# A change to a kernel

A Trainium2 kernel in Tile. Each change is traced through the code before it is run; then its result is given, and at the end why.

## The inputs

From the reference program:

~~~python
D_MODEL = 1024
BATCH = 1
SEQ = 1024
DEPTH = 2
DEC_BATCH = 1
DEC_SEQ = 512
PAST_LEN = 128
N_MIXERS = 2
HEAD_DIM = 64
E_MIX = D_MODEL
A_GROUPS = ((128, 1), (512, 4), (2048, 16))
N_GROUPS_A = len(A_GROUPS)
H_A = E_MIX // HEAD_DIM
BLK_A = 64
QKV_A = 3 * N_GROUPS_A * E_MIX
IN_A = QKV_A + E_MIX
H_B = E_MIX // HEAD_DIM
KV_B = 4
REP_B = H_B // KV_B
WIN_B = 128
BLK_B = 128
DQ_B = H_B * HEAD_DIM
DKV_B = KV_B * HEAD_DIM
IN_B = DQ_B + 2 * DKV_B + E_MIX
N_LAYERS_A = (DEPTH + 1) // 2
N_LAYERS_B = DEPTH // 2
DEEPNORM_ALPHA = (2.0 * DEPTH) ** 0.25
DEEPNORM_BETA = (8.0 * DEPTH) ** -0.25
LN_EPS = 1e-5
kernel_name = "hybrid_dilated_swa_gqa_encoder"
_drawn_inputs = setup_inputs
def setup_inputs(seed: int = 0) -> dict:
    key = jax.random.key(seed)
    ks = jax.random.split(key, 15)
    f32 = jnp.float32
    d_sc = D_MODEL ** -0.5
    e_sc = E_MIX ** -0.5
    return {
        "x_prompt": jax.random.normal(ks[0], (BATCH, SEQ, D_MODEL), f32),
        "x_sample": jax.random.normal(ks[1], (DEC_BATCH, DEC_SEQ, D_MODEL), f32),
        "c_prompt": jax.random.normal(ks[2], (BATCH, D_MODEL), f32),
        "c_sample": jax.random.normal(ks[3], (DEC_BATCH, D_MODEL), f32),
        "w_mod": jax.random.normal(ks[4], (DEPTH, D_MODEL, 3 * D_MODEL), f32) * (0.5 * d_sc),
        "b_mod": jax.random.normal(ks[5], (DEPTH, 3 * D_MODEL), f32) * 0.01,
        "ln_g": 1.0 + 0.02 * jax.random.normal(ks[6], (DEPTH, D_MODEL), f32),
        "ln_b": 0.02 * jax.random.normal(ks[7], (DEPTH, D_MODEL), f32),
        "w_in_a": jax.random.normal(ks[8], (N_LAYERS_A, D_MODEL, IN_A), f32) * d_sc,
        "w_out_a": jax.random.normal(ks[9], (N_LAYERS_A, E_MIX, D_MODEL), f32) * (e_sc * DEEPNORM_BETA),
        "w_in_b": jax.random.normal(ks[10], (N_LAYERS_B, D_MODEL, IN_B), f32) * d_sc,
        "w_out_b": jax.random.normal(ks[11], (N_LAYERS_B, E_MIX, D_MODEL), f32) * (e_sc * DEEPNORM_BETA),
        "sink_b": jax.random.normal(ks[12], (N_LAYERS_B, H_B), f32),
    }
def setup_inputs(seed=0):
    import zlib
    import numpy as np
    out = dict(_drawn_inputs(seed))
    spreads = {}
    factors = {'b_mod': 32.658, 'sink_b': 33.016}
    for name, (base, spread) in spreads.items():
        noise = np.random.default_rng([zlib.crc32(name.encode()), seed]).standard_normal(out[name].shape)
        drawn = base * np.exp(spread * noise) if base else spread * noise
        out[name] = __import__('jax').numpy.asarray(drawn.astype(out[name].dtype))
    for name, factor in factors.items():
        out[name] = (out[name] * factor).astype(out[name].dtype)
    return out
~~~

## The kernel

This version passes the check below. Parts that the changes do not touch are left out, as marked.

~~~python
from collections import deque
from contextlib import ExitStack
import numpy as np
import concourse.bass as bass
import concourse.tile as tile
from concourse import mybir
from concourse._compat import with_exitstack
F32 = mybir.dt.float32
F32R = mybir.dt.float32r
AF = mybir.ActivationFunctionType
ALU = mybir.AluOpType
D = 1024
NK = D // 128
NP = 8
NH = 16
DH = 64
ALPHA = 4.0 ** 0.25
EPS = 1e-5
SLOTS = 6
NSLAB = 45
EARLY = 4
HUGE = 8e30
SLOPES = [float(np.float32(2.0 ** (-8.0 * i / NH))) for i in range(1, NH + 1)]
def patterns():
    def fill(t, k, dil, reach):
        rel = np.abs(k[None, :] - t[:, None])
        return np.where((rel % dil == 0) & (rel <= reach), -8.0 * rel, -HUGE).astype(np.float32)
    out = []
    i = np.arange(128)
    for nr in (8, 4):
        for a in range(nr // 4):
            t = 4 * a + nr * i
            out.append(fill(t, np.concatenate([4 * c + nr * i for c in range(nr // 4)]), 4, 256))
            out.append(fill(t, t, 16, 1024))
    out.append(fill(i, np.arange(256) - 64, 1, 64))
    out.append(fill(i, np.arange(384) - 128, 1, 128))
    return np.ascontiguousarray(np.concatenate(out, axis=1))
P23 = {1024: 0, 512: 768}
PG1 = 1024
PB = 1280
class Slabs:
    def __init__(self, pool, n):
        self.pool, self.free, self.of, self.n = pool, deque(range(n)), {}, 0
        self.low = n
    def get(self, dtype=F32, shape=(128, 1024)):
        assert self.free, [t.name for _, t in self.of.values()]
        i = self.free.popleft()
        self.low = min(self.low, len(self.free))
        self.n += 1
        t = self.pool.tile(list(shape), dtype, tag=f"slab{i}", name=f"s{self.n}_{i}")
        self.of[id(t)] = (i, t)
        return t
    def put(self, *tiles):
        for t in tiles:
            i, _ = self.of.pop(id(t))
            self.free.append(i)
@with_exitstack
def trunk(ctx: ExitStack, tc: tile.TileContext, x_p, x_s, c_p, c_s, w_mod, b_mod, ln_g, ln_b,
          w_in_a, w_out_a, w_in_b, w_out_b, sink_b, pat_d, id_d, y_p, y_s):
    nc = tc.nc
    PSUM = bass.MemoryType.PSUM
    const = ctx.enter_context(tc.tile_pool(name="const", bufs=1))
    wk = ctx.enter_context(tc.tile_pool(name="wk", bufs=2))
    slab_pool = ctx.enter_context(tc.tile_pool(name="slabs", bufs=1))
    dram = ctx.enter_context(tc.tile_pool(name="scratch", bufs=1, space=bass.MemoryType.DRAM))
    pj = ctx.enter_context(tc.tile_pool(name="pj", bufs=2, space=PSUM))
    ps_s = ctx.enter_context(tc.tile_pool(name="ps_s", bufs=2, space=PSUM))
    ps_t = ctx.enter_context(tc.tile_pool(name="ps_t", bufs=3, space=PSUM))
    ps_o = ctx.enter_context(tc.tile_pool(name="ps_o", bufs=1, space=PSUM))
    slabs = Slabs(slab_pool, NSLAB)
    TOK = {"p": 1024, "s": 512}
    REQ = {"p": 0, "s": 1}
    x_in = {("p", 0): x_p[0], ("s", 0): x_s[0]}
    for r in "ps":
        x_in[r, 1] = dram.tile([TOK[r], D], F32, name=f"x1_{r}")
    y_out = {"p": y_p[0], "s": y_s[0]}
    g_d = {(r, l): dram.tile([NP, 128, TOK[r]], F32, name=f"g_{r}{l}") for r in "ps" for l in range(2)}
    gate_d = {(r, l): dram.tile([D], F32, name=f"gate_{r}{l}") for r in "ps" for l in range(2)}
    ident = const.tile([128, 128], F32, name="ident")
    pat = const.tile([128, 1024], F32, name="pat")
    mhalf = const.tile([128, 1], F32, name="mhalf")
    sinks = const.tile([128, NH], F32, name="sinks")
    ones = const.tile([128, 32], F32, name="ones")
    sc = const.tile([128, NK, 32], F32, name="sc")
    modT = [const.tile([128, 2, 24], F32, name=f"modT{l}") for l in range(2)]
    bT = [const.tile([128, 24], F32, name=f"bT{l}") for l in range(2)]
# ... lines 87 to 89 left out
    def slot():
        now[0] += 1
        due = [f for t, f in delayed if t <= now[0]]
        delayed[:] = [(t, f) for t, f in delayed if t > now[0]]
        for f in due:
            f()
        for q in list(queues):
            q.t += 1
            while q.left and q.done * q.slots < q.t * q.n:
                q.step()
            if not q.left:
                queues.remove(q)
    def after(n, f):
        delayed.append((now[0] + n, f))
    class Queue:
        def __init__(self, tasks, slots):
            self.left, self.n, self.slots, self.t, self.done = deque(tasks), len(tasks), slots, 0, 0
        def step(self):
            f = self.left.popleft()
            self.done += 1
            if f is not None:
                f()
    def spread(tasks, slots):
        q = Queue(tasks, slots)
        queues.append(q)
        return q
    def flush(q):
        while q.left:
            q.step()
        if q in queues:
            queues.remove(q)
    def drain():
        while delayed or queues:
            slot()
    turn = [0]
    def copy(out, in_):
        turn[0] ^= 1
        if turn[0]:
            nc.scalar.activation(out, in_, AF.Copy)
        else:
            nc.vector.tensor_copy(out, in_)
    def load_c():
        rows = slabs.get()
        crow = rows[0:16, 0:128]
        nc.sync.dma_start(crow[0:8], c_p[0].rearrange("(k p) -> k p", p=128))
        nc.sync.dma_start(crow[8:16], c_s[0].rearrange("(k p) -> k p", p=128))
        return rows
    def make_sc(rows):
        crow, th = rows[0:16, 0:128], rows[0:16, 128:256]
        nc.scalar.activation(th, crow, AF.Tanh, scale=0.5)
        nc.vector.scalar_tensor_tensor(th, th, 1.0, crow, ALU.add, ALU.mult)
        nc.vector.tensor_scalar(th, th, 0.5, None, ALU.mult)
        t = ps_t.tile([128, 512], F32, tag="t", name="t")
        nc.tensor.transpose(t[:, 0:16], th, ident[0:16, 0:16])
        nc.vector.memset(sc, 0.0)
        nc.vector.tensor_copy(sc[:, :, 0:2].rearrange("p k r -> p r k"),
                              t[:, 0:16].rearrange("p (r k) -> p r k", r=2))
    def load_b(l, rows):
        brow = rows[0:24, 256 + 128 * l:384 + 128 * l]
        nc.sync.dma_start(brow, b_mod[l].rearrange("(k p) -> k p", p=128))
        return brow
    def make_b(l, brow):
        t = ps_t.tile([128, 512], F32, tag="t", name="t")
        nc.tensor.transpose(t[:, 0:24], brow, ident[0:24, 0:24])
        nc.vector.tensor_copy(bT[l], t[:, 0:24])
        nc.vector.tensor_scalar(bT[l][:, 8:16], bT[l][:, 8:16], 1.0, None, ALU.add)
    def load_mod(l, third, k):
        t = slabs.get()
        nc.sync.dma_start(t, w_mod[l, k * 128:(k + 1) * 128, third * D:(third + 1) * D])
        return t
    def mod_mm(ts):
        a = ps_t.tile([128, 512], F32, tag="t", name="t")
# ... lines 162 to 171 left out
        m = wk.tile([128, 512], F32, tag="stg", name="modrow")
        nc.scalar.activation(m, a, AF.Copy)
        return m
    def mod_add(ts, acc, k, r, c):
        o, w = (t[:, c * 512:(c + 1) * 512] for t in (acc[r], ts[k]))
        if k:
            nc.vector.scalar_tensor_tensor(o, w, sc[:, k, r:r + 1], o, ALU.mult, ALU.add)
        else:
            nc.vector.tensor_scalar(o, w, sc[:, k, r:r + 1], None, ALU.mult)
        if (r, c) == (1, 1):
            slabs.put(ts[k])
    def mod_sum(acc):
        a = ps_t.tile([128, 512], F32, tag="t", name="t")
        for c in range(2):
            for r in range(2):
                g = 2 * c + r
                nc.tensor.matmul(a[32 * g:32 * g + 32, :], lhsT=ones, rhs=acc[r][:, c * 512:(c + 1) * 512],
                                 start=True, stop=True, tile_position=(0, 32 * g))
        slabs.put(*acc)
        m = wk.tile([128, 512], F32, tag="stg", name="modrow")
        nc.scalar.activation(m, a, AF.Copy)
        return m
    def mod_tr(l, third, m, parts=2):
        t = ps_t.tile([128, 4, 128], F32, tag="t", name="t")
        for cb in range(4):
            nc.tensor.transpose(t[:, cb, :], m[:, cb * 128:(cb + 1) * 128], ident)
        u = wk.tile([128, 4, 128], F32, tag="stg", name="modcol")
# ... lines 199 to 211 left out
    U = {}
    def u_alloc(r, l, h=None):
        if h is None:
            for part in range(2):
                for k in range(NK):
                    U[r, l, part, k] = slabs.get(F32R)
        else:
            for k in range(NK):
                U[r, l, h, k] = slabs.get(F32R, (128, 2, 512))
    def u_free(r, l, hs=range(2)):
        for h in hs:
            for k in range(NK):
                if (r, l, h, k) in U:
                    slabs.put(U.pop((r, l, h, k)))
    def u_cols(r, l, k, part, c0, n):
        if (r, l) == ("p", 0):
            t = U[r, l, part, k]
        else:
            t = U[r, l, c0 // 512, k][:, part]
            c0 %= 512
        return t[:, c0:c0 + n]
    turn2 = [0]
    def u_split(r, l, k, s, c0, n):
        hi, lo = (u_cols(r, l, k, part, c0, n) for part in range(2))
        nc.scalar.activation(hi, s, AF.Copy)
        turn2[0] ^= 1
        (nc.vector if l == 0 and turn2[0] else nc.gpsimd).tensor_tensor(lo, s, hi.bitcast(F32), ALU.subtract)
    def u_make(r, l, h, k, xs, b0=0):
        n = len(xs)
        t = ps_t.tile([128, 4, 128], F32, tag="t", name="t")
        for b in range(n):
            nc.tensor.transpose(t[:, b, :], xs[b][:, k * 128:(k + 1) * 128], ident)
        s = wk.tile([128, 512], F32, tag="stg", name="ustg")[:, :128 * n]
        m = modT[l][:, REQ[r], :]
        nc.scalar.activation(s, t[:, :n].rearrange("p b t -> p (b t)"), AF.Identity,
                             bias=m[:, k:k + 1], scale=m[:, 8 + k:9 + k])
        u_split(r, l, k, s, 512 * h + 128 * b0, 128 * n)
    def load_x(r, l, h, b0=0, n=4):
        xs = []
        for b in range(b0, b0 + n):
            t = slabs.get()
            if l == 0:
                rows = x_in[r, 0].rearrange("(m r) c -> r m c", m=128)[4 * h + b]
            else:
                rows = x_in[r, l][h * 512 + b * 128:h * 512 + b * 128 + 128, :]
            nc.sync.dma_start(t, rows)
            xs.append(t)
        return xs
    plan = []
    loads = []
    def chunk(srcs, groups, pre=None, post=None, deep=0, keep=None, how="pool"):
        plan.append((range(len(loads), len(loads) + len(srcs)), groups, pre, post, deep, keep))
        loads.extend((src, how) for src in srcs)
    raw_t, w_t, ahead = {}, {}, [0, 0]
    early, first_st = {}, {}
    def w_load():
        i = ahead[0]
        if i < len(loads):
            ahead[0] += 1
            src, _ = loads[i]
            k = src[0][2].shape[0] // 128
            t = slabs.get(F32, (128, k, D // k))
            for o, n, ap in src:
                nc.sync.dma_start(t[:, :, o:o + n], ap.rearrange("(k p) c -> p k c", p=128))
            raw_t[i] = t
    depth = [2]
    def w_fetch():
        while ahead[0] < min(ahead[1] + depth[0], len(loads)):
            w_load()
    def w_split():
        i = ahead[1]
        if i < len(loads):
            ahead[1] += 1
            t = raw_t.pop(i)
# ... lines 286 to 303 left out
    def run_plan():
        for i, (tiles, groups, pre, post, deep, keep) in enumerate(plan):
# ... lines 306 to 310 left out
            if keep is not None:
                keep.extend(ws)
            live = len(ws)
            most = 1 + deep + max(live, len(plan[i + 1][0]) if i + 1 < len(plan) else 0)
            for gi, (rows, ncol, operands, evac) in enumerate(groups):
                a = pj.tile([128, 512], F32, tag="a", name="a")[:rows, :ncol]
                per = 4 if ncol == 512 else 8
                for n, (lhsT, rhs) in enumerate(operands(ws)):
                    nc.tensor.matmul(a, lhsT=lhsT, rhs=rhs, start=(n == 0), stop=(n == 3 * NK - 1))
                    if n % per == per - 1 and n < 3 * NK - 1:
                        slot()
                        if n in (7, 15) and live + len(w_t) < most:
                            w_split()
                evac(a)
# ... lines 325 to 330 left out
    def proj(r, l, h, evac, done=None):
        def operands(ws):
            for k in range(NK):
                hi, lo = (w[:, k, :] for w in ws[0])
                u = [u_cols(r, l, k, part, 512 * h, 512) for part in range(2)]
                yield from ((hi, u[0]), (hi, u[1]), (lo, u[0]))
                if done:
                    done(k)
        return 128, 512, operands, evac
    def proj_v(r, l, c0, evac):
        def operands(ws):
            for k in range(NK):
                hi, lo = (w[:, k % 4, :] for w in ws[k // 4])
                u = [u_cols(r, l, k, part, c0, 128) for part in range(2)]
                yield from ((u[0], hi), (u[1], hi), (u[0], lo))
        return 128, 256, operands, evac
    def cols(ap):
        return [[(0, 128, ap)]]
    class Step:
        pass
    def att_a(s):
        ss = []
        nm = wk.tile([128, 2], F32, tag="nm", name="nm", bufs=4)
        s.P = []
        ts = [ps_s.tile([128, 384], F32, tag="s", name="s") for _ in range(2)]
        s.scores(ts)
        for h, t in enumerate(ts):
            p = wk.tile([128, 384], F32, tag="P", name="P", bufs=4)
            nc.vector.tensor_tensor_reduce(
                out=p[:, :s.n], in0=t[:, :s.n], in1=s.bias(h), op0=ALU.add, op1=ALU.max,
                scale=0.125, scalar=-3e38, accum_out=s.st[:, s.b, h, 0:1])
            s.P.append(p)
        nc.vector.tensor_scalar(nm, s.st[:, s.b, :, 0], -1.0, None, ALU.mult)
        for h in range(2):
            p = s.P[h]
            nc.scalar.activation(p[:, :s.n], p[:, :s.n], AF.Exp, bias=nm[:, h:h + 1],
                                 accum_out=s.st[:, s.b, h, 1:2])
    def att_b(s):
        if s.first:
            s.pair.PT = [wk.tile([128, 6, 128], F32, tag="PT", name="PT", bufs=4) for _ in range(2)]
        for h in range(2):
            t = ps_t.tile([128, 4, 128], F32, tag="t", name="t")
            pt = s.pair.PT[h][:, 0 if s.first else 3:]
            for i, (c0, n, r0, *_) in enumerate(s.keys):
                nc.tensor.transpose(t[0:r0 + n, i, :], s.P[h][:, c0 - r0:c0 + n], ident)
            i = 0
            while i < len(s.keys):
                _, n, r0, *_ = s.keys[i]
                j = i + 1
                while n == 128 and j < len(s.keys) and s.keys[j][1] == 128:
                    j += 1
                if h == 0:
                    nc.scalar.activation(pt[r0:r0 + n, i:j], t[r0:r0 + n, i:j], AF.Copy)
                else:
                    nc.vector.tensor_copy(pt[r0:r0 + n, i:j], t[r0:r0 + n, i:j])
                i = j
    def att_c(pair):
        o = ps_o.tile([128, 256], F32, tag="o", name="o")
        a, b = pair.steps
        at = {k[4]: i for i, k in enumerate(b.keys)}
        both = [(i, at[k[4]]) for i, k in enumerate(a.keys) if k[4] in at]
        ops = [(a.keys[i], slice(i, 4 + j, 3 + j - i), slice(0, 256)) for i, j in both]
        for n, s in enumerate(pair.steps):
            ops += [(k, slice(3 * n + i, 3 * n + i + 1), slice(128 * n, 128 * n + 128)) for i, k in enumerate(s.keys)
                    if i not in [x[n] for x in both]]
        fresh = [True, True]
        for m, ((_, n, r0, v, _), blocks, cs) in enumerate(ops):
            steps = range(cs.start // 128, cs.stop // 128)
            stop = not any(both or o2[2] == cs for o2 in ops[m + 1:])
            for h in range(2):
                nc.tensor.matmul(o[64 * h:64 * h + 64, cs], lhsT=v(h)[r0:r0 + n, :],
                                 rhs=pair.PT[h][r0:r0 + n, blocks, :], start=fresh[steps[0]], stop=stop)
            for x in steps:
                fresh[x] = False
        out = a.into.rearrange("p (b q) -> p b q", q=128)[:, a.b:b.b + 1:b.b - a.b]
        copy(out, o.rearrange("p (b q) -> p b q", q=128))
    class Pair:
        pass
    def pipeline(steps):
        tasks = []
        n = len(steps)
        for i, s in enumerate(steps):
            s.first = i % 2 == 0
            if s.first:
                s.pair = Pair()
                s.pair.steps = steps[i:i + 2]
            else:
                s.pair = steps[i - 1].pair
        for i in range(n + 3):
            if 2 <= i < n + 2:
                tasks.append(lambda s=steps[i - 2]: att_b(s))
            if i < n:
                tasks.append(lambda s=steps[i]: att_a(s))
            elif i < n + 2:
                tasks.append(None)
            if i >= 4 and i % 2 == 0:
                tasks.append(lambda s=steps[i - 4]: att_c(s.pair))
        return tasks + [None]
    def load_pat(c0, n, o=0):
        nc.sync.dma_start(pat[:, o:o + n], pat_d[:, c0:c0 + n])
    def bias_tile(h, c0, n, tag, bufs):
        t = wk.tile([128, n], F32, tag=tag, name=tag, bufs=bufs)
        nc.gpsimd.tensor_scalar(t, pat[:, c0:c0 + n], SLOPES[h], 1.0, ALU.mult, ALU.mult)
        return t
    class Pack:
        def __init__(self, S, names, dtype):
            per = 1024 // S
            self.tiles = [slabs.get(dtype, (128, per, S)) for _ in range(-(-len(names) // per))]
            self.a = {m: self.tiles[i // per][:, i % per] for i, m in enumerate(names)}
        def __getitem__(self, m):
            return self.a[m]
        def free(self):
            slabs.put(*self.tiles)
    ST = ["Q0", "Q1", "KK0", "KK1", "KL0", "KL1"]
    def perm(ap, S):
        return ap.rearrange("p (r m) -> p m r", m=128)
    def nat(ap, nr):
        return ap.rearrange("p (m r) -> p m r", r=nr)
    def half_view(ap, S, h, sort):
        if sort:
            return nat(ap, S // 128).rearrange("p m r -> p r m")[:, 4 * h:4 * h + 4], (
                lambda a: a.rearrange("p (r m) -> p r m", m=128))
        return ap[:, 512 * h:512 * h + 512], (lambda a: a)
    def stack_q(a, pk, S, h, sort):
        w, f = zip(*(half_view(pk[f"Q{e}"], S, h, sort) for e in range(2)))
        me = [slice(64 * e, 64 * e + 64) for e in range(2)]
        for e in range(2):
            nc.scalar.activation(w[e][me[e]], f[e](a[me[e]]), AF.Copy)
        for e in range(2):
            nc.vector.tensor_tensor(w[e][me[1 - e]], f[e](a[me[e]]), w[e][me[e]].bitcast(F32), ALU.subtract)
    def stack_k(a, pk, S, h, sort):
        w, f = zip(*(half_view(pk[f"KK{e}"], S, h, sort) for e in range(2)))
        wl, _ = zip(*(half_view(pk[f"KL{e}"], S, h, sort) for e in range(2)))
        me = [slice(64 * e, 64 * e + 64) for e in range(2)]
        for e in range(2):
            nc.scalar.activation(w[e][me[e]], f[e](a[me[e]]), AF.Copy)
        for e in range(2):
            nc.vector.tensor_tensor(wl[e][me[e]], f[e](a[me[e]]), w[e][me[e]].bitcast(F32), ALU.subtract)
        if h == S // 512 - 1:
            def double(m):
                for e in range(2):
                    nc.sync.dma_start(pk[f"{m}{e}"][me[1 - e]].bitcast(F32), pk[f"{m}{e}"][me[e]].bitcast(F32))
            after(2, lambda: double("KK"))
            after(4, lambda: double("KL"))
    def plain(a, dst, S, h, sort):
        w, f = half_view(dst, S, h, sort)
        copy(w, f(a))
    def stacked_scores(t, q, kk, kl):
        nc.tensor.matmul(t, lhsT=q, rhs=kk, start=True, stop=False)
        nc.tensor.matmul(t, lhsT=q, rhs=kl, start=False, stop=True)
    def plain_scores(t, q, k, h, q0, k0, n):
        r = slice(64 * h, 64 * h + 64)
        nc.tensor.matmul(t, lhsT=q[r, q0:q0 + 128], rhs=k[r, k0:k0 + n], start=True, stop=True)
    def silu_z(a, dst, S, h, sort):
        th = wk.tile([128, 512], F32, tag="stg", name="th")
        nc.scalar.activation(th, a, AF.Tanh, scale=0.5)
        w, f = half_view(dst, S, h, sort)
        nc.vector.scalar_tensor_tensor(w, f(th), 1.0, f(a), ALU.add, ALU.mult)
    def v_chunks(vt, v, chunks):
        t = ps_t.tile([128, 4, 128], F32, tag="t", name="t")
# ... lines 491 to 493 left out
        i = 0
        while i < len(chunks):
            s, r0, _, m = chunks[i]
            j = i + 1
            while m == 128 and j < len(chunks) and chunks[j][3] == 128 and chunks[j][0] == chunks[j - 1][0] + 1:
                j += 1
            e = chunks[j - 1][0] + 1
            copy(v[r0:r0 + m, s:e], t[r0:r0 + m, s - s0:e - s0])
            i = j
    def v1_group(st, S, h):
        def evac(a):
            if S == 512:
                st["VT"] = wk.tile([128, 512], F32, tag="stg", name="vt")
# ... lines 507 to 509 left out
            w, f = half_view(vt, S, h, True)
            copy(w, f(a))
            if h == S // 512 - 1:
                v = st["V1"].rearrange("p (s c) -> p s c", c=128)
                nb = S // 128
                ch = [(0, 64, S - 64, 64), (0, 0, 0, 64)] + [(s, 0, 128 * s - 64, 128) for s in range(1, nb)]
                parts = [[c for c in ch if c[0] // 4 == i] for i in range(nb // 4)]
                for i, c in enumerate(parts):
                    def f(c=c, last=(i == len(parts) - 1)):
                        v_chunks(vt, v, c)
                        if last and S == 1024:
                            slabs.put(vt)
                    after(3 + 2 * i, f)
        return evac
    def v23_group(st, S, b):
        def evac(a):
            if S == 512:
                copy(st["pp"].tiles[2][:, :, 128 * b:128 * b + 128], a.rearrange("p (g c) -> p g c", g=2))
            else:
                for i, m in enumerate(("V4", "V16")):
                    turn[0] ^= i
                    copy(st[m][:, 128 * b:128 * b + 128], a[:, 128 * i:128 * i + 128])
        return evac
    def steps_23(p, r, st):
        S = TOK[r]
        nb = S // 128
        out = []
        for b in (0, 4, 1, 5, 2, 6, 3, 7) if nb == 8 else range(nb):
# ... lines 538 to 541 left out
            def vv(t, i):
                return lambda h: t[:, i, 64 * h:64 * h + 64]
            if S == 1024:
                r4, a = b % 4, b // 4
                s.n = 384
                s.keys = [(0, 128, 0, vv(v4, r4), r4), (128, 128, 0, vv(v4, r4 + 4), r4 + 4),
                          (256, 128, 0, vv(v16, b), 16 + b)]
                def keys(t, r4=r4):
                    return t.rearrange("p (a r m) -> p r a m", a=2, r=4)[:, r4]
                def scores(ts, b=b, keys=keys):
                    pk = st["pk4"]
                    for h, t in enumerate(ts):
                        stacked_scores(t[:, 0:256], pk[f"Q{h}"][:, 128 * b:128 * b + 128],
                                       keys(pk[f"KK{h}"]), keys(pk[f"KL{h}"]))
                    for h, t in enumerate(ts):
                        plain_scores(t[:, 256:384], st["Q16"], st["K16"], h, 128 * b, 128 * b, 128)
                s.bias = lambda h, a=a: st["bias23"][h][:, 384 * a:384 * a + 384]
            else:
                s.n = 256
                s.keys = [(0, 128, 0, vv(v4, b), b), (128, 128, 0, vv(v16, b), 16 + b)]
                def scores(ts, b=b):
                    for i, m in enumerate(("4", "16")):
                        for h, t in enumerate(ts):
                            plain_scores(t[:, 128 * i:128 * i + 128], st["Q" + m], st["K" + m], h,
                                         128 * b, 128 * b, 128)
                s.bias = lambda h: st["bias23"][h]
            s.scores = scores
            s.into = st["O23"]
            out.append(s)
        return out
    def steps_1(p, r, st):
        S = TOK[r]
        nb = S // 128
        v = st["V1"].rearrange("p (s c) -> p s c", c=128)
        def vv(i):
            return lambda h: v[:, i, 64 * h:64 * h + 64]
        out = []
        for b in range(nb):
# ... lines 580 to 582 left out
            s.n = k1 - k0
            s.keys = []
            c = 0
            for i in (b, b + 1):
                if i == 0:
                    s.keys.append((c, 64, 0, vv(0), i))
                    c += 64
                elif i == nb:
                    s.keys.append((c, 64, 64, vv(0), i))
                    c += 64
                else:
                    s.keys.append((c, 128, 0, vv(i), i))
                    c += 128
            off = k0 - (128 * b - 64)
            s.bias = lambda h, off=off, n=s.n: st["bias1"][h][:, off:off + n]
            def scores(ts, b=b, k0=k0, n=s.n, pk=st["pk1"]):
                for h, t in enumerate(ts):
                    stacked_scores(t[:, :n], pk[f"Q{h}"][:, 128 * b:128 * b + 128],
                                   pk[f"KK{h}"][:, k0:k0 + n], pk[f"KL{h}"][:, k0:k0 + n])
            s.scores = scores
            s.into = st["O1"]
            out.append(s)
        return out
    st_d = {r: [dram.tile([TOK[r], 4], F32, name=f"st_{r}{p}") for p in range(NP)] for r in "ps"}
    f_d = {(r, l): [dram.tile([(4 if l == 0 else 2) * TOK[r] // 128, 128], F32, name=f"f_{r}{l}_{p}")
                    for p in range(NP)] for r in "ps" for l in range(2)}
    def exchange(p, r, st):
        nb = TOK[r] // 128
        nc.sync.dma_start(st_d[r][p].rearrange("(m r) s -> m r s", r=nb), st["st23"].rearrange("q b h s -> q b (h s)"))
        st["st23n"] = wk.tile([128, nb, 2, 2], F32, tag="st23n", name="st23n")
        nc.sync.dma_start(st["st23n"].rearrange("q b h s -> q b (h s)"),
                          st_d[r][p].rearrange("(b q) s -> q b s", q=128))
    def merge_tasks(p, r, l, st, use=None):
        S = TOK[r]
        nb = S // 128
        nf = 2 if l == 0 else 1
        def m1():
            a = st["st1"]
            M = wk.tile([128, nb, 2], F32, tag="M", name="M", bufs=1)
            st["dd"] = wk.tile([128, 2, nb, 2], F32, tag="dd", name="dd", bufs=1)
            if l == 0:
                other = st["st23n"][:, :, :, 0]
            else:
                other = sinks[:, 2 * p:2 * p + 2].unsqueeze(1).to_broadcast([128, nb, 2])
            nc.vector.tensor_tensor(M, a[:, :, :, 0], other, ALU.max)
            nc.vector.tensor_tensor(st["dd"][:, 0], a[:, :, :, 0], M, ALU.subtract)
            nc.vector.tensor_tensor(st["dd"][:, 1], other, M, ALU.subtract)
            nc.scalar.activation(st["dd"], st["dd"], AF.Exp)
        def m2():
            dd = st["dd"]
            t = wk.tile([128, 2, nb, 2], F32, tag="tt", name="tt", bufs=1)
# ... lines 634 to 640 left out
            f = wk.tile([128, nf, 2, nb], F32, tag="f", name="f", bufs=1)
# ... lines 642 to 645 left out
        def m3():
            n = nf * 2 * nb
            t = ps_t.tile([128, 512], F32, tag="t", name="t")
            nc.tensor.transpose(t[0:n, 0:128], st["f"].rearrange("p f h b -> p (f h b)"), ident)
            ft = wk.tile([128, 512], F32, tag="stg", name="ft")[:, 0:128]
# ... lines 651 to 659 left out
        def m4():
            F = st["F"]
            if l == 0:
                nc.gpsimd.tensor_tensor(st["O1"], st["O1"], F["F0"], ALU.mult)
                nc.vector.tensor_tensor(nat(F["F1"], nb), perm(st["O23"], S), nat(F["F1"], nb), ALU.mult)
            else:
                (nc.vector if use else nc.gpsimd).tensor_tensor(st["O1"], st["O1"], F["F0"], ALU.mult)
        def m5():
            o = st["O1"]
            if l == 0:
                nc.vector.tensor_tensor(o, o, st["F"]["F1"], ALU.add)
            nc.vector.tensor_tensor(o, o, st["Z"], ALU.mult)
            if use:
                use(o)
            nc.sync.dma_start(g_d[r, l][p], o)
            st["F"].free()
            st["OZ"].free()
        return [m1, None, None, m2, None, None, m3, None, None, None, None, m4, None, m5]
    def layer_a(r, half=None, done=None, use=None):
        S = TOK[r]
# ... lines 680 to 683 left out
        for p in range(NP):
            st = {}
            def wcols(g, t, p=p):
                c = g * 3072 + t * 1024 + p * 128
                return w[:, c:c + 128]
            def alloc23(st=st, p=p):
# ... lines 690 to 697 left out
                def bias():
                    if p == 0:
                        load_pat(P23[S], n)
                    st["bias23"] = [bias_tile(2 * p + h, 0, n, "bias", 2) for h in range(2)]
                if S == 512 and p == 0:
                    after(20, bias)
                else:
                    bias()
                st["st23"] = wk.tile([128, nb, 2, 2], F32, tag="st23", name="st23")
                st["st1"] = wk.tile([128, nb, 2, 2], F32, tag="st1", name="st1", bufs=3)
            def begin1(st=st, p=p):
                st["OZ"] = Pack(S, ["O23", "O1", "Z", "V1"], F32)
                for m in st["OZ"].a:
                    st[m] = st["OZ"][m]
                st["pk1"] = Pack(S, ST, F32R)
                if p == 0 and r == "s":
                    load_pat(PG1, 256, 768)
                st["bias1"] = [bias_tile(2 * p + h, 768, 256, "bias1", 2) for h in range(2)]
                st["q23"] = spread([None] + pipeline(steps_23(p, r, st)), 4 * SLOTS * len(halves) - 2)
            def end1(st=st, p=p):
                flush(st["q23"])
                exchange(p, r, st)
                if S == 1024:
                    st["pk4"].free()
                st["pp"].free()
                tasks = [None] + pipeline(steps_1(p, r, st)) + [st["pk1"].free] + merge_tasks(p, r, 0, st)
                if r == "p" and p == NP - 1:
                    spread(tasks[:-14] + merge_tasks(p, r, 0, st, use), 36)
                else:
                    spread(tasks, 6 * SLOTS * len(halves) - 2)
            def ev(kind, h, st=st, p=p):
                if kind == "q4":
# ... lines 730 to 746 left out
                return v1_group(st, S, h)
            early_p = r == "s" and p == 0
            if early_p:
                first_st["st"] = st
            def kinds(*seq):
                for kind, src in seq:
                    end = p == NP - 1 and kind == "z"
                    chunk(cols(src), [proj(r, 0, h, ev(kind, h), done if end and h == len(halves) - 1 else None) for h in halves],
                          pre={"V1": begin1, "q4": alloc23 if early_p else None}.get(kind),
                          post=end1 if kind == "z" else None, deep=-4 if end and r == "p" else 2 if early_p and kind[1:] in ("4", "16") else int(S == 512 and p < 4),
                          how="act" if r == "s" and (p or kind == "q4") else "pool")
            v4, v16 = wcols(1, 2), wcols(2, 2)
            seq = [("q4", wcols(1, 0)), ("k4", wcols(1, 1)), ("q16", wcols(2, 0)), ("k16", wcols(2, 1))]
# ... lines 760 to 769 left out
    def layer_b(r, half=None, done=None, use=None):
        S = TOK[r]
# ... lines 772 to 776 left out
        def alloc_kv():
            kv["k"] = Pack(S, [f"{m}{g}" for g in range(4) for m in ("KK", "KL")], F32R)
            kv["vt"] = [slabs.get() for _ in halves]
        def k_evac(c, h):
            def f(a):
                cols = slice(512 * h, 512 * h + 512)
                hi, lo = ([kv["k"][f"{m}{2 * c + e}"][:, cols] for e in range(2)] for m in ("KK", "KL"))
                me = [slice(64 * e, 64 * e + 64) for e in range(2)]
                for e in range(2):
                    for rows in (me[e], me[1 - e]):
                        nc.scalar.activation(hi[e][rows], a[me[e]], AF.Copy)
                for e in range(2):
                    for rows in (me[e], me[1 - e]):
                        nc.vector.tensor_tensor(lo[e][rows], a[me[e]], hi[e][me[e]].bitcast(F32), ALU.subtract)
            return f
        def v_at(i, g):
            t, o = kv["vt"][i // 4], (i % 4) * 256 + g * 64
            return t[:, o:o + 64]
        def v_evac(i):
            return lambda a: copy(kv["vt"][i // 4][:, (i % 4) * 256:(i % 4) * 256 + 256], a)
        for c in range(2):
            chunk(cols(w[:, 1024 + c * 128:1152 + c * 128]), [proj(r, 1, h, k_evac(c, h)) for h in halves],
                  pre=alloc_kv if c == 0 else None, how="fast" if r == "s" else "pool", deep=int(r == "s"))
        chunk([[(0, 256, w[k:k + 512, 1280:1536])] for k in (0, 512)],
              [proj_v(r, 1, 128 * i, v_evac(i)) for i in range(nb)], how="fast" if r == "s" else "pool")
        def steps(p, st):
            g = p // 2
            out = []
            for b in range(nb):
# ... lines 806 to 809 left out
                def vv(i):
                    return lambda h: v_at(i, g)
                s.keys = [(128 * (i - i0), 128, 0, vv(i), i) for i in range(i0, i1)]
                off = 128 * (i0 - (b - 1))
                s.bias = lambda h, off=off, n=s.n: st["bias"][:, h, off:off + n]
                def scores(ts, b=b, k0=128 * i0, n=s.n):
                    for h, t in enumerate(ts):
                        stacked_scores(t[:, :n], st["q"][f"Q{h}"][:, 128 * b:128 * b + 128],
                                       kv["k"][f"KK{g}"][:, k0:k0 + n], kv["k"][f"KL{g}"][:, k0:k0 + n])
                s.scores = scores
                s.into = st["O1"]
                out.append(s)
            return out
        for p in range(NP):
            st = {}
            def alloc(st=st, p=p):
                st["q"] = Pack(S, ["Q0", "Q1"], F32R)
                st["OZ"] = Pack(S, ["O1", "Z"], F32)
                st["O1"], st["Z"] = st["OZ"]["O1"], st["OZ"]["Z"]
                st["st1"] = wk.tile([128, nb, 2, 2], F32, tag="st1", name="st1", bufs=3)
                if p == 0 and r == "s":
                    load_pat(PB, 384)
                st["bias"] = wk.tile([128, 2, 384], F32, tag="bias", name="bias")
                for h in range(2):
                    nc.gpsimd.tensor_scalar(st["bias"][:, h], pat[:, 0:384], SLOPES[2 * p + h], 1.0,
                                            ALU.mult, ALU.mult)
            def begin(st=st, p=p):
                if "q" in last:
                    flush(last["q"])
                def done():
                    st["q"].free()
                    if p == NP - 1:
                        kv["k"].free()
                        slabs.put(*kv["vt"])
                tasks = [None] + pipeline(steps(p, st)) + [done]
                soon = r == "p" and p == NP - 1
                m = merge_tasks(p, r, 1, st, use if soon else None)
                n = 2 * SLOTS * len(halves)
                if soon:
                    last["q"] = spread(tasks, 22)
                    spread([None] * 23 + m, 23 + len(m))
                else:
                    last["q"] = spread(tasks, n - 1)
                    last["m"] = spread([None] * n + m, int(n + len(m)))
            chunk(cols(w[:, p * 128:p * 128 + 128]),
                  [proj(r, 1, h, (lambda a, h=h, st=st: stack_q(a, st["q"], S, h, False))) for h in halves],
                  pre=alloc)
            chunk(cols(w[:, 1536 + p * 128:1664 + p * 128]),
                  [proj(r, 1, h, (lambda a, h=h, st=st, p=p: (silu_z(a, st["Z"], S, h, False), half(p, h) if half else None)),
                        done if p == NP - 1 and h == len(halves) - 1 else None) for h in halves],
                  post=begin, deep=-4 if p == NP - 1 and r == "p" else 0)
        return last
    ROW = {}
    def load_row(name, ap):
        ROW[name] = slabs.get()
        nc.sync.dma_start(ROW[name], ap.partition_broadcast(128))
    def free_rows(*names):
        slabs.put(*(ROW.pop(n) for n in names))
    class Block:
        def __init__(self, r, l, b):
            self.r, self.l, self.b = r, l, b
            self.t = slice(128 * b, 128 * b + 128)
        def load(self, k0=0, k1=NP):
            if k0 == 0:
                self.raw = slabs.get(F32, (128, NK, 128))
            nc.sync.dma_start(self.raw[:, k0:k1], g_d[self.r, self.l][k0:k1, :, self.t].rearrange("k p t -> p k t"))
        def load_x(self):
            self.x = slabs.get()
            nc.sync.dma_start(self.x, x_in[self.r, self.l][self.t, :])
        def alloc(self):
            self.hi, self.lo = (slabs.get(F32R, (128, NK, 128)) for _ in range(2))
        def split(self, k1=NP):
            if k1 == NP:
                self.alloc()
            hi, lo, raw = self.hi[:, :k1], self.lo[:, :k1], self.raw[:, :k1]
            nc.scalar.activation(hi, raw, AF.Copy)
            nc.vector.tensor_tensor(lo, raw, hi.bitcast(F32), ALU.subtract)
            slabs.put(self.raw)
        def split_last(self, o):
            hi, lo, s = self.hi[:, NP - 1], self.lo[:, NP - 1], o[:, self.t]
            nc.scalar.activation(hi, s, AF.Copy)
            nc.vector.tensor_tensor(lo, s, hi.bitcast(F32), ALU.subtract)
        def group(self, W, c, then):
            def operands(_):
                for k in range(NK):
                    hi, lo = (w[:, k % 2, :] for w in W[4 * c + k // 2])
                    yield from ((self.hi[:, k, :], hi), (self.lo[:, k, :], hi), (self.hi[:, k, :], lo))
                if c == 1:
                    slabs.put(self.hi, self.lo)
            def evac(a):
                y = wk.tile([128, 512], F32, tag="stg", name="ystg")
                cs = slice(512 * c, 512 * c + 512)
                x = self.x[:, cs]
                if c == 0:
                    self.s6 = wk.tile([128, 2, 6], F32, tag="s6", name="s6", bufs=4)
                nc.vector.tensor_tensor(y, a, ROW["gate" + self.r][:, cs], ALU.mult)
                nc.vector.scalar_tensor_tensor(x, x, ALPHA, y, ALU.mult, ALU.add)
                nc.vector.bn_stats(self.s6[:, c], x)
                if c == 1:
                    then()
            return 128, 512, operands, evac
        def stat(self):
            P = nc.gpsimd
            self.mv = mv = wk.tile([128, 2], F32, tag="mv", name="mv", bufs=4)
            self.nm = nm = wk.tile([128, 1], F32, tag="nmr", name="nmr", bufs=4)
            nc.vector.bn_aggr(mv, self.s6)
            P.tensor_scalar(nm, mv[:, 0:1], -1.0, 1.0, ALU.mult, ALU.mult)
            P.tensor_scalar(mv[:, 1:2], mv[:, 1:2], EPS, None, ALU.add)
            P.tensor_tensor(mv[:, 1:2], mv[:, 1:2], mhalf, ALU.pow)
            P.tensor_tensor(nm, nm, mv[:, 1:2], ALU.mult)
        def norm(self, cs=slice(0, D)):
            x = self.x[:, cs]
            nc.scalar.activation(x, x, AF.Identity, bias=self.nm, scale=self.mv[:, 1:2])
        def scale(self, engine, cs=slice(0, D)):
            x = self.x[:, cs]
            engine.tensor_tensor(x, x, ROW["g"][:, cs], ALU.mult)
        def shift(self, engine, cs=slice(0, D)):
            x = self.x[:, cs]
            engine.tensor_tensor(x, x, ROW["b"][:, cs], ALU.add)
            out = y_out[self.r] if self.l else x_in[self.r, 1]
            nc.sync.dma_start(out[self.t, cs], x)
        def free(self):
            slabs.put(self.x)
        def finish(self):
            V, P = nc.vector, nc.gpsimd
            e = (V, P) if self.b % 2 else (P, V)
            keep = (self.r, self.l) == ("s", 0)
            return [self.stat, None, None, None, self.norm, None, lambda: self.scale(e[0]), None, None,
                    lambda: self.shift(e[1])] + ([] if keep else [self.free])
        def finish_last(self):
            V, P = nc.vector, nc.gpsimd
            self.stat()
            parts = [slice(0, 512), slice(512, 1024)]
            for cs in parts:
                self.norm(cs)
            for cs in parts:
                self.scale(V, cs)
                self.shift(V, cs)
            self.free()
    def out_layer(l, first, p0):
        w = (w_out_a if l == 0 else w_out_b)[0]
        W = []
        blocks = first + [Block("s", l, b) for b in (2, 3)] + [p0] + [Block("p", l, b) for b in range(1, 8)]
        n = len(blocks)
        def ahead_of(j):
            def f():
                if j + 1 < n:
                    after(2, blocks[j + 1].load_x)
                    after(5, (lambda: p0.split(NP - 1)) if blocks[j + 1] is p0 else blocks[j + 1].split)
                if j + 2 < n:
                    k = blocks[j + 2]
                    if k is p0:
                        after(6, lambda: k.load(0, NP - 1))
                        after(9, k.alloc)
                        after(11, lambda: load_row("gatep", gate_d["p", l]))
                    else:
                        after(8, k.load)
            return f
        def then(j):
            def f():
                k = blocks[j]
                if l == 1 and j == n - 1:
                    k.finish_last()
                    return
                t = k.finish()
                if j == n - 1:
                    t.append(lambda: free_rows("g", "b", "gatep"))
                if l == 0 and j == 3:
                    t += [None, lambda: u_alloc("s", 1, 0)]
                    t += [lambda c=c: u_make("s", 1, 0, c, [b.x for b in blocks[:4]]) for c in range(NK)]
                    t.append(lambda: [b.free() for b in blocks[:4]])
                t = [None] * (8 if j == 0 else 1) + t
                spread(t, len(t))
                if j == 3:
                    free_rows("gates")
            return f
        def tiles(c):
            return [[(0, 512, w[256 * i:256 * i + 256, 512 * c:512 * c + 512])] for i in range(4)]
        def begin():
            after(1, blocks[1].load_x)
            after(8, blocks[2].load)
        def second():
            ahead_of(1)()
            after(11, lambda: load_row("g", ln_g[l]))
            after(11, lambda: load_row("b", ln_b[l]))
        chunk(tiles(0), [blocks[j].group(W, 0, then(j)) for j in range(2)], pre=begin, keep=W, deep=3)
        chunk(tiles(1), [blocks[j].group(W, 1, then(j)) for j in range(2)], pre=second, keep=W, deep=-1)
# ... lines 997 to 999 left out
    with tc.manual_schedule():
        def bg_mod(l, third):
            box = {"t": []}
            tasks = [lambda: box.update(acc=[slabs.get(), slabs.get()])]
            for k in range(NK + 2):
                if k < NK:
                    tasks.append(lambda k=k: box["t"].append(load_mod(l, third, k)))
                if k > 1:
                    tasks += [lambda k=k, r=r, c=c: mod_add(box["t"], box["acc"], k - 2, r, c)
                              for r in range(2) for c in range(2)]
            return tasks + [lambda: box.update(m=mod_sum(box["acc"])), lambda: mod_tr(l, third, box["m"], 1)]
        def bg_u(l, h):
            box = {}
            tasks = [lambda: u_alloc("p", l, None if l == 0 else h)] if (l, h) != (0, 1) else []
            for b in (0, 2):
                tasks += [lambda b=b: box.update(x=load_x("p", l, h, b, 2)), None, None, None]
                tasks += [lambda k=k, b=b: u_make("p", l, h, k, box["x"], b) for k in range(NK)]
                tasks.append(lambda: slabs.put(*box["x"]))
            return tasks
        def start_bg():
            nc.sync.dma_start(sinks, sink_b[0].partition_broadcast(128))
            spread([None] * 3 + bg_mod(0, 2) + bg_mod(1, 0) + bg_mod(1, 1) + bg_mod(1, 2)
                   + bg_u(0, 0) + bg_u(0, 1), 360)
        p0 = [Block("p", l, 0) for l in range(2)]
        first = [[Block("s", l, b) for b in range(2)] for l in range(2)]
        def last_half(l):
            def f(p, h):
                if p == NP - 1 and h == 0:
                    depth[0] = 2
                    if l == 1:
                        u_free("p", l, [0])
                        w_fetch()
                    first[l][0].load()
            return f
        def last_k(l):
            a, b = first[l]
            tasks = {1: (w_split, b.load), 2: (w_split,), 4: (a.split, w_split),
                     6: (b.split, w_split, a.load_x, lambda: load_row("gates", gate_d["s", l]))}
            def f(k):
                for part in range(2):
                    if ("p", l, part, k) in U and (l == 0 or part == 1):
                        slabs.put(U.pop(("p", l, part, k)))
                for t in tasks.get(k, ()):
                    t()
            return f
# ... lines 1045 to 1053 left out
        def hook(i, f):
            tiles, groups, old, *rest = plan[i]
            plan[i] = (tiles, groups, (lambda: (f(), old() if old else None)), *rest)
# ... lines 1057 to 1061 left out
        def early_bias(tiles, m):
            box = {}
            def acc(k0):
                if k0 == 0:
                    for i in tiles:
                        box[i] = wk.tile([128, 128], F32, tag="acc", name="acc")
# ... lines 1068 to 1076 left out
            def add():
                t = ps_t.tile([128, 512], F32, tag="t", name="t")
                for n, i in enumerate(tiles):
                    nc.tensor.matmul(t[:, n:n + 1], lhsT=box[i], rhs=ones[:, 0:1], start=True, stop=True)
                c = wk.tile([128, 2], F32, tag="col", name="col")
                nc.vector.tensor_copy(c, t[:, 0:2])
                for n, i in enumerate(tiles):
                    d = first_st["st"][("Q4", "K4", "Q16", "K16")[i]]
                    nc.vector.tensor_scalar(d, d, c[:, n:n + 1], None, ALU.add)
            return [lambda k=k: acc(k) for k in range(0, NK, 2)] + [None] * 3 + [add]
        def u_scaled(k, t, m, u):
            hi, lo = u[:, 0], u[:, 1]
            nc.scalar.activation(hi, t, AF.Copy, scale=m[:, 8 + k:9 + k])
            nc.vector.scalar_tensor_tensor(lo, t, m[:, 8 + k:9 + k], hi.bitcast(F32), ALU.mult, ALU.subtract)
        def u_whole(k, t, m, u):
            hi, lo = u[:, 0], u[:, 1]
            if k % 2:
                nc.vector.tensor_scalar(t, t, m[:, 8 + k:9 + k], m[:, k:k + 1], ALU.mult, ALU.add)
                nc.vector.tensor_copy(hi, t)
                nc.vector.tensor_tensor(lo, t, hi.bitcast(F32), ALU.subtract)
            else:
                nc.scalar.activation(t, t, AF.Identity, bias=m[:, k:k + 1], scale=m[:, 8 + k:9 + k])
                nc.scalar.activation(hi, t, AF.Copy)
                nc.gpsimd.tensor_tensor(lo, t, hi.bitcast(F32), ALU.subtract)
# ... lines 1101 to 1114 left out
        for k in range(NK):
            t = ps_t.tile([128, 4, 128], F32, tag="t", name="t")
# ... lines 1117 to 1134 left out
        def whole():
            for k in range(NK):
                new.append(slabs.get(F32R, (128, 2, 512)))
                u_whole(k, xk[k], m, new[k])
            slabs.put(*xT)
        def swap():
            for k in range(NK):
                slabs.put(U["s", 0, 0, k])
                U["s", 0, 0, k] = new[k]
        def shift():
            box["m"] = mod_mm(mods[1])
# ... lines 1146 to 1155 left out
_INS = ["x_prompt", "x_sample", "c_prompt", "c_sample", "w_mod", "b_mod", "ln_g", "ln_b",
        "w_in_a", "w_out_a", "w_in_b", "w_out_b", "sink_b"]
_OUTS = [((1, 1024, 1024), "float32"), ((1, 512, 1024), "float32")]
def kernel(**inputs):
# ... lines 1160 to 1168 left out
    for name, a in host:
        arrays[f"in_{name}_dram"] = a
        args.append(nc.dram_tensor(f"in_{name}_dram", a.shape, _mybir.dt.from_np(a.dtype), kind="ExternalInput").ap())
    for i, (shape, dtype) in enumerate(_OUTS):
        dt = _mybir.dt.from_np(_np.dtype(dtype))
        args.append(nc.dram_tensor(f"out_{i}_dram", shape, dt, kind="ExternalOutput").ap())
# ... lines 1175 to 1179 left out
~~~

## The check

Each version is built for the chip and then run in the instruction-level simulator with its race detector on. The run must end, and the outputs must be finite and agree with the reference within bounds. A version can fail by a data race, a semaphore race, a deadlock, NaN or inf, wrong values, a read of memory that it has not written, or a refusal by the build. The simulator fills memory that was never written with NaN and refuses most reads of bytes that still belong to an earlier tile. Tile gives a tile its slot at its first write; tiles of one tag take their slots in the order in which the code first writes them, while other ready work may be reordered; a deadlock over slots is found when the kernel is built.

## Change 1, to the kernel above

~~~diff
--- before.py
+++ after.py
@@ -384,8 +384,18 @@
                 else:
                     nc.vector.tensor_copy(pt[r0:r0 + n, i:j], t[r0:r0 + n, i:j])
                 i = j
-    def att_c(pair):
-        o = ps_o.tile([128, 256], F32, tag="o", name="o")
+    def att_c(quad):
+        o = ps_o.tile([128, 512], F32, tag="o", name="o")
+        for at, pair in zip((0, 256), quad):
+            values(pair, o[:, at:at + 256])
+        a, b = quad[0].steps
+        if b.b == a.b + 1:
+            out = a.into[:, 128 * a.b:128 * a.b + 512]
+        else:
+            out = a.into.rearrange("p (j i q) -> p i j q", j=2, q=128)[:, a.b:a.b + 2]
+            o = o.rearrange("p (i j q) -> p i j q", i=2, j=2)
+        copy(out, o)
+    def values(pair, o):
         a, b = pair.steps
         at = {k[4]: i for i, k in enumerate(b.keys)}
         both = [(i, at[k[4]]) for i, k in enumerate(a.keys) if k[4] in at]
@@ -402,8 +412,6 @@
                                  rhs=pair.PT[h][r0:r0 + n, blocks, :], start=fresh[steps[0]], stop=stop)
             for x in steps:
                 fresh[x] = False
-        out = a.into.rearrange("p (b q) -> p b q", q=128)[:, a.b:b.b + 1:b.b - a.b]
-        copy(out, o.rearrange("p (b q) -> p b q", q=128))
     class Pair:
         pass
     def pipeline(steps):
@@ -417,14 +425,14 @@
             else:
                 s.pair = steps[i - 1].pair
         for i in range(n + 3):
+            if i >= 6 and i % 4 == 2:
+                tasks.append(lambda q=[steps[i - 6].pair, steps[i - 4].pair]: att_c(q))
             if 2 <= i < n + 2:
                 tasks.append(lambda s=steps[i - 2]: att_b(s))
             if i < n:
                 tasks.append(lambda s=steps[i]: att_a(s))
             elif i < n + 2:
                 tasks.append(None)
-            if i >= 4 and i % 2 == 0:
-                tasks.append(lambda s=steps[i - 4]: att_c(s.pair))
         return tasks + [None]
     def load_pat(c0, n, o=0):
         nc.sync.dma_start(pat[:, o:o + n], pat_d[:, c0:c0 + n])
~~~

### Trace

1. The diff, hunk by hunk.
- Hunk 1: `att_c` takes two pairs. The tile `o` (pool `ps_o`, tag "o", bufs=1) grows from [128, 256] to [128, 512] fp32. One `copy` of 512 columns goes to `a.into` through one of two views.
- Hunk 1, end: the matmul loop becomes `values(pair, o)`, called on `o[:, 0:256]` and `o[:, 256:512]`.
- Hunk 2: the per-pair `out` view and `copy` are removed.
- Hunk 3: in `pipeline`, `att_c` is queued at `i >= 6 and i % 4 == 2`, at the head of the trip, ahead of `att_b` and `att_a`. It touches the lifetime of tag "PT" (bufs=4) and the task count.

2. PSUM space. 512 × 4 B = 2048 B, one bank. PSUM tiles are padded to a bank, so the total stays pj 2 + ps_s 2 + ps_t 3 + ps_o 1 = 8 banks. Each matmul writes 128 or 256 columns inside that bank.

3. Is every pair covered? `range(n + 3)` with n = 8 runs i = 0..10. At i = 6 the quad is `steps[0].pair`, `steps[2].pair`; at i = 10 it is `steps[4].pair`, `steps[6].pair`. With n = 4, i runs 0..6 and i = 6 gives pairs 0 and 1. `q=[...]` is bound when the lambda is made, after the first loop has set `s.pair`. The `att_b` of step j is queued at i = j + 2: step 3 at i = 5, step 7 at i = 9, each before its quad. All four pairs, or both, are reached with `pair.PT` assigned.

4. Does tag "PT" run out? `att_b` makes two PT tiles when `s.first`. For n = 8: i = 2 makes tiles 1, 2; i = 4 makes 3, 4; i = 6 makes 5, 6; i = 8 makes 7, 8. At i = 6 `att_c` is now appended before `att_b(steps[4])`, so all readers of tiles 1 to 4 are in the program before tile 5 is first written. Within one pipeline the peak is four live tiles in four slots, with nothing to spare. Before the change a pipeline also reached four, from `att_b` at i = 4 until `att_c` in the same trip.

5. Do two pipelines overlap on the tag? In layer A, `end1` does `flush(st["q23"])` before it spreads `steps_1`. The reverse order has no flush: the `steps_1` queue of head pair p may still run when `begin1` of p + 1 starts q23. Count for S = 1024: the pipeline has 8 `att_b`, 10 `att_a`/None, 2 `att_c`, 1 None = 21 tasks (23 before). With the leading None, `pk1.free` and 14 merge tasks that is 37 over 6·6·2 − 2 = 70 slots, taking `len(halves)` as 2. The last `att_c` is task 21, due near slot 38; before it was task 23 of 39, near slot 40. For S = 512: the pipeline has 12 tasks, 28 in all over 34 slots, last `att_c` is task 12, near slot 14. Between `end1` and the next `begin1` lie q4, k4, q16, k16 and the V4/V16 chunk. A 512-column group calls `slot()` at n = 3, 7, 11, 15, 19, five times; four chunks give at least 40 slots (two halves) or 20 (one half). Both exceed 38 and 14, and the last `att_c` falls earlier than before. The order of the remaining chunks is in left-out lines of layer_a and run_plan. In layer B, `begin` has `flush(last["q"])` ahead of the new spread. The tag has one user at a time.

6. Can the held slots form a cycle? The write of tile 5 (ScalarE) and tile 6 (VectorE) waits on the release of tiles 1, 2, that is on the quad's matmuls. Those need the "o" slot, freed by the previous quad's `copy`, earlier in program order, and PT tiles written at i ≤ 5. Every wait points backwards in the traced order. Tag "P" (bufs=4): `att_b(i-2)` still precedes `att_a(i)`, so steps i−1 and i hold the four slots as before.

7. Two accumulation groups now share a bank: does the second `start=True` harm the first? The Trainium skill, "PSUM — Partial Sum Buffer", states that a first matmul clears the written-bits of the whole bank on the quadrants it writes, not the data, and that matmuls complete in program order. `values` issues all matmuls of pair A before any of pair B, so A's sums are complete when B's start clears bits over columns 0:256, and no later matmul addresses them. Within `values`, `fresh = [True, True]` is new per call. With `both` non-empty, the first op covers `slice(0, 256)` with start on each h (partitions 0:64 and 64:128, separate quadrants), and the rest accumulate. With `both` empty (S = 512, `steps_23`, keys b and 16 + b): step a starts columns 0:128, adds its second key, then step b starts columns 128:256 and adds. The groups run one after another. Columns 256:512 are opened by a start in each case, so stale bits there are cleared.

8. The contiguous view, `b.b == a.b + 1`. For `steps_1`, layer B `steps` and S = 512 `steps_23`, blocks come from `range(nb)`; the assignment of `s.b` is left out. Quad 0 holds blocks 0, 1, 2, 3 at columns 0, 128, 256, 384 of `o`, and `out` is `into[:, 0:512]`. Quad 1 has a.b = 4, `into[:, 512:1024]`, the end of a 1024-column row. For S = 512 the one quad fills 0:512. Both sides are [128, 512].

9. The strided view. Order is `(0, 4, 1, 5, 2, 6, 3, 7)`, so quad 0 is pairs (0, 4), (1, 5) and b.b = 4 ≠ 1. `"p (j i q) -> p i j q", j=2, q=128` on 1024 columns gives i = 4, block = 4j + i. Slice `[:, 0:2]` yields (i, j) = blocks 0, 4, 1, 5. `o` as `(i j q)` has column 256i + 128j + q: pair i, step j, the same order. Quad 1 has a.b = 2, slice `[:, 2:4]`, blocks 2, 6, 3, 7, matching steps 4 to 7. All eight blocks of `O23` are written once. The destination has steps 128, 512, 1 with counts 2, 2, 128, all within the row; its largest offset is 3·128 + 512 + 127 = 1023. Three free dims, fp32, PSUM source and SBUF destination on ScalarE or VectorE: legal for both.

10. Removed copy and its neighbours. The read of `o` now follows all matmuls of both pairs; Tile orders it after them and holds the single "o" slot until it ends, so no engine reads the bank while TensorE writes it. `tasks[:-14]` still strips the 14 merge tasks. In the `soon` case, 23 tasks over 22 slots end by slot 22, before the 23 Nones run out. `st["pp"].free`, `pk1.free` and `done` come after the last `att_c`. Halving the calls of `copy` shifts `turn` parity, which only picks the engine; both arms copy fp32.

11. Pacing against delayed writes. q23 now has 22 tasks in place of 24 over the same slots, so early tasks come slightly later; the first read of V4/V16 moves from i = 4 to i = 6. V1, written through `after(3 + 2 * i, f)`, is likewise first read later. Slab frees in the `steps_1` queue move earlier or stay, which eases `slabs.get`.

12. Weighing. No fault was followed to a failure. The riskiest new access is the first write of PT tiles 5 and 6 with all four slots held; it is closed by the `att_c` append standing ahead of `att_b` in the trip. Second is the start of pair B in the shared bank, closed by the sequential `values` calls. The residual risk is an overlap of two pipelines on "PT", resting partly on left-out lines. The forecast is a pass.

Verdict before the run: it passes the check (chance of passing: 88 in 100).

### Result

The version failed with a data race.

~~~text
PsumBankConflict: PSUM bank conflict (core 0): PE WRITE(o_1231) and the earlier PE WRITE(o_1231) both use PSUM bank 7, partitions 0-31, and nothing orders them: the earlier instruction is PE instruction #559 and engine PE is only synchronized with PE instructions through #540. PSUM collision: two Tensor Engine matmuls from different row tiles (stationary operands at SBUF partitions 0 and 64, tiling mode 64x64) write the same PSUM bank quadrant (partitions 0-63 and 0-63) without ordering. The PE array runs different row tiles of one tiling mode concurrently; on trn2 this is NRT error 1004 (PSUM_COLLISION) at 4 or more fp32 columns per matmul and silently wrong sums at 1-2 columns.
Prior Instruction I-1234 :  PE Matmult out=[dt.float32@o_1231_set:[[512, 64], [1, 128]]] in=[dt.float32@PT_1077_set:[[768, 64], [1, 128]], dt.float32@s72_4_704_set+512:[[1024, 64], [1, 64]]] start_tensor_calc=False stop_tensor_calc=False tile_size=(64, 64) tile_position=(0, 0) 
Current Instruction I-1242 :  PE Matmult wait:S[Activation_49]>=70 out=[dt.float32@o_1231_set+384:[[512, 64], [1, 128]]] in=[dt.float32@PT_1171_set+49664:[[768, 64], [1, 128]], dt.float32@s72_4_704_set+66048:[[1024, 64], [1, 64]]] start_tensor_calc=False stop_tensor_calc=True tile_size=(64, 64) tile_position=(64, 0)  update:S[PE_49]++1
~~~

## Trying a fix

The message names two TensorE writes to o_1231, bank 7: I-1234 at tile_position (0, 0), and I-1242 at (64, 0), element 384, both 64x64, unordered. Column 384 is step 3 of a quad. In `steps_1`, block 0's first key is `(c, 64, 0, vv(0), i)` and block nb - 1's last is `(c, 64, 64, vv(0), i)`. With S = 512 both blocks fall in one quad. Formerly each pair had its own `o` and `copy`; `for at, pair in zip((0, 256), quad)` puts both row tiles in one bank with no read between. A repair can remove one row tile or order the two. Contracting the last key over all 128 rows, with zeroed PT rows 0:64, keeps the single copy; an extra bank would exceed eight. S = 1024 parts blocks 0 and 7 by quad.

~~~diff
--- before.py
+++ after.py
@@ -378,4 +378,6 @@
                 _, n, r0, *_ = s.keys[i]
                 j = i + 1
+                if r0:
+                    nc.vector.memset(pt[0:r0, i:j], 0.0)
                 while n == 128 and j < len(s.keys) and s.keys[j][1] == 128:
                     j += 1
@@ -409,6 +411,6 @@
             stop = not any(both or o2[2] == cs for o2 in ops[m + 1:])
             for h in range(2):
-                nc.tensor.matmul(o[64 * h:64 * h + 64, cs], lhsT=v(h)[r0:r0 + n, :],
-                                 rhs=pair.PT[h][r0:r0 + n, blocks, :], start=fresh[steps[0]], stop=stop)
+                nc.tensor.matmul(o[64 * h:64 * h + 64, cs], lhsT=v(h)[0:r0 + n, :],
+                                 rhs=pair.PT[h][0:r0 + n, blocks, :], start=fresh[steps[0]], stop=stop)
             for x in steps:
                 fresh[x] = False
~~~

No matmul into `o` now starts at row 64, so only the row tile at 0 remains beside full-height matmuls, a mix that the kernel already had inside a pair. V1's slot 0 holds finite values in both halves, and the zero PT rows cancel the added ones. No tile is added. New risks are the VectorE memset into a PT tile that ScalarE also fills, and a second fault hidden behind this one, such as slot timing on PT. A pass is likely. Chance of passing: 89 in 100.

The patched version passed the check.

The run confirms that the race is gone and the outputs still agree; the patched version was not run on a chip. This is a cure: the two row tiles no longer meet in the bank, and no wait stands in for them. All of the change is kept. It gives up the half-height contraction of the last block and adds a memset for each head, at S = 1024 too, where the fault did not arise. That both halves of V1's slot 0 are filled rests partly on left-out lines of `v_chunks`; the passing run agrees with it.

## Why change 1 failed

The rule is in the message and in the Trainium skill, "PSUM — Partial Sum Buffer": matmuls from different row tiles of one tiling mode that write one bank and quadrant need ordering by software, whatever the columns.

Before the change each pair had its own `o` tile in a one-slot pool, so the second pair's matmuls waited for the first's `copy`.

On a chip an overlap raises error 1004. Whether these two overlap across the six 128-row matmuls between them was not run.

The trace in hindsight. Step 7 went wrong. It asked only about written-bits and closed on "matmuls complete in program order" and "The groups run one after another". Ordered completion does not exclude overlap, and the page it cited warns that two row tiles writing one bank and quadrant collide. No step listed `r0` and `n` for the matmuls newly sharing `o`, though step 3 had already found that n = 4 puts pairs 0 and 1 in one call.

Step 10 visited the removed `copy` but checked only reader against writer. It missed that this copy, through the one-slot tag "o", was the wait between the two pairs' matmuls. Step 12 therefore closed the shared bank wrongly with "the sequential `values` calls". The task and slot counts of steps 5, 10 and 11 recount correctly. The trace named no second fault, and the patched version showed none.

To carry over. When a change merges the matmuls of two PSUM tiles into one tile or removes the evacuation between them, list each matmul's `lhsT` start partition and row count. Partial-height matmuls from different row tiles of one tiling mode that write one bank and quadrant need a wait or an explicit drain between them, even at disjoint columns; otherwise give each row tile a bank of its own, bring them to one row tile, or contract over all 128 rows in place of one of the tiles, as the patch does.
